# A change to a kernel

A Trainium2 kernel in raw Bass. Each change is traced through the code before it is run; then its result is given, and at the end why.

## The inputs

From the reference program:

~~~python
D_MODEL = 1024
BATCH = 1
SEQ = 512
DEPTH = 2
CHUNK = 64
Q_BLOCK = 128
PLE_DIM = 256
EPS = 1e-6
NEG_INF = -1e30
SGU_WIDTH = 512
SGU_GROUPS = 4
SGU_GROUP_DIM = SGU_WIDTH // SGU_GROUPS
SGU_BLOCK = 128
POOL_WINDOWS = (2, 4, 8, 16)
POOL_WIDTH = 512
POOL_GROUPS = len(POOL_WINDOWS)
POOL_GROUP_DIM = POOL_WIDTH // POOL_GROUPS
MLA_HEADS = 4
MLA_NOPE = 128
MLA_ROPE = 64
MLA_QK = MLA_NOPE + MLA_ROPE
MLA_V = 128
MLA_WIDTH = MLA_HEADS * MLA_V
MLA_Q_RANK = 256
MLA_KV_RANK = 128
ROPE_THETA = 10000.0
SB_HEADS = 4
SB_HEAD_DIM = 128
SB_WIDTH = SB_HEADS * SB_HEAD_DIM
N_BRANCH = 4
IN_SIZES = (SGU_WIDTH, SGU_WIDTH, SGU_WIDTH,
            POOL_WIDTH, POOL_WIDTH,
            MLA_Q_RANK, MLA_KV_RANK, MLA_ROPE, MLA_WIDTH,
            SB_WIDTH, SB_WIDTH, SB_WIDTH, SB_WIDTH,
            N_BRANCH * D_MODEL)
N_IN = sum(IN_SIZES)
kernel_name = 'hybrid_gated_parallel_streaming_block'
~~~

The reference program's inputs, by name, type and shape:

~~~text
x: float32 [1, 512, 1024]
p: float32 [2, 1, 512, 256]
positions: int32 [1, 512]
norm_g: float32 [2, 1024]
w_in: float32 [2, 1024, 9664]
ln_v_g: float32 [2, 512]
ln_v_b: float32 [2, 512]
sgu_w: float32 [2, 4, 128, 128]
sgu_b: float32 [2, 4, 128]
w_a_out: float32 [2, 512, 1024]
pool_w: float32 [2, 4, 128, 128]
pool_scale: float32 [2, 512]
w_b_out: float32 [2, 512, 1024]
cq_norm_g: float32 [2, 256]
w_uq: float32 [2, 256, 768]
ckv_norm_g: float32 [2, 128]
w_ukv: float32 [2, 128, 1024]
q_norm_g: float32 [2, 192]
k_norm_g: float32 [2, 192]
w_c_out: float32 [2, 512, 1024]
w_d_out: float32 [2, 512, 1024]
w_o: float32 [2, 1024, 1024]
w_ple: float32 [2, 256, 1024]
ple_norm_g: float32 [2, 1024]
w_ple_gate: float32 [2, 1024, 1024]
~~~

## The kernel

This version passes the check below. Parts that the changes do not touch are left out, as marked.

~~~python
from contextlib import ExitStack
import numpy as np
import concourse.bass as bass
from concourse import mybir
F32 = mybir.dt.float32
F32R = mybir.dt.float32r
BF16 = mybir.dt.bfloat16
I32 = mybir.dt.int32
ALU = mybir.AluOpType
ACT = mybir.ActivationFunctionType
AXIS_X = mybir.AxisListType.X
P = 128
D_MODEL, SEQ, DEPTH = 1024, 512, 2
KD = D_MODEL // P
TB = SEQ // P
G = 4
PLE = 256
ROPE = 64
HALF = ROPE // 2
QK = P + ROPE
EPS = 1e-6
NEG = -1e30
# ... lines 23 to 26 left out
LAT = 448
# ... lines 28 to 34 left out
RING = 4
# ... lines 36 to 57 left out
def columns(*parts):
    made, at = {}, 0
    for name, width in parts:
        made[name] = slice(at, at + width)
# ... lines 62 to 71 left out
ROW_AT = {3: 0, 2: 512, 0: 896, 1: 1024}
# ... lines 73 to 75 left out
MERGE_BANKS = (4, 5, 6, 0, 1, 2, 3, 7)
# ... lines 77 to 80 left out
ROUND = 12582912.0
def after(n):
    assert n >= 0
    return n + 1
class Steps:
    def __init__(self, done):
        self.done, self.n = done, 0
    def next(self):
        self.n += 1
        return self.n
def build(nc, x_in, p_in, pos_in, w_in, par_in, rows_in, const_in, out):
    ctx = ExitStack()
    with ctx:
        def sb(name, shape, dt=F32):
            return ctx.enter_context(nc.sbuf_tensor(name, shape, dt))
        K = 1024
        CH = 8 * P * 4
        ARENA = 85 * K
        WIDE = G * SEQ
# ... lines 100 to 104 left out
        w_hi_t = [sb(f"w_hi{s}", [P, 8, P], F32R) for s in range(RING)]
        ident = sb("ident", [P, P])
        ones = sb("ones", [P, P])
# ... lines 108 to 113 left out
        cs_tok = sb("cs_tok", [P, TB, 2, HALF])
# ... lines 115 to 120 left out
        gain_d = sb("gain_d", [P, 2 * ROPE])
        ring_at = (nc.sbuf_base + 127) // 128 * 128
        sb("arena", [P, (RING * CH + ARENA + 96) // 4])
        arena_at = ring_at + RING * CH
        def at(name, offset, shape, dt=F32, base=arena_at):
            return nc.alloc_sbuf_tensor_at(name, shape, dt, offset=base + offset)
# ... lines 127 to 133 stand in the diff
            assert o <= stop * K <= ARENA, (items, o)
            return made
        act_hi = at("act_hi", 0, [P, 2 * WIDE], F32R, act_at)
        act_lo = at("act_lo", 2 * WIDE * 4, [P, 2 * WIDE], F32R, act_at)
# ... lines 138 to 140 left out
        n_sq, n_acc, n_r = plan(24, 32, ("n_sq", [2, SEQ], F32), ("n_acc", [SEQ], F32), ("n_r", [SEQ], F32))
# ... lines 142 to 147 left out
        lat_t, krs, r_b, n_t, xh = plan(
            58, 79, ("lat_t", [TB, 3 * P], F32), ("krs", [TB, 2, HALF], F32), ("r_b", [SEQ], F32),
            ("n_t", [2, SEQ], F32), ("xh", [TB, SEQ], F32))
        (lat_sq,) = plan(71, 77, ("lat_sq", [TB, 3 * P], F32))
        near = plan(58, 64, ("pool_hi0", [SEQ], F32R), ("pool_lo0", [SEQ], F32R), ("pool_hi1", [SEQ], F32R))
        near += plan(69, 71, ("pool_lo1", [SEQ], F32R))
# ... lines 154 to 166 stand in the diff
            36, 60, *[(n, [PAIR, SEQ], F32R) for n in ("kn_hi", "kn_lo", "qn_hi", "qn_lo")],
            *[(n, [SEQ], F32R) for n in ("kr_hi", "kr_lo", "qr_hi", "qr_lo")])
        k_sq, q_sq = plan(36, 46, ("k_sq", [TB, PAIR, P], F32), ("q_sq", [TB, PAIR, QK], F32))
        k_tok, q_tok, k_rot, q_rot = plan(
            60, 72, ("k_tok", [TB, PAIR, P], F32), ("q_tok", [TB, PAIR, P], F32),
            ("k_rot", [TB, PAIR, 2, HALF], F32), ("q_rot", [TB, PAIR, 2, HALF], F32))
# ... lines 173 to 192 left out
        ps = ctx.enter_context(nc.psum_tensor("ps", [P, 8 * 512], F32))
        def bank(b, n=512):
            return ps[:, b * 512:b * 512 + n]
        def banks(b, n, width):
            return ps[:, b * 512:(b + n) * 512].rearrange("p (b c) -> p b c", b=n)[:, :, 0:width]
        def sem(name):
            return ctx.enter_context(nc.semaphore(name))
        def sems(names):
            return [sem(n) for n in names.split()]
        x_loaded = [sem(f"x_loaded{d}") for d in range(KD)]
        pos_loaded, par_loaded, const_loaded, rows_loaded, p_loaded, out_stored = sems(
            "pos_loaded par_loaded const_loaded rows_loaded p_loaded out_stored")
        first_hi_made, first_lo_made, last_half = sems("first_hi_made first_lo_made last_half")
        raw_loaded = [sem(f"raw_loaded{s}") for s in range(RING)]
# ... lines 207 to 214 stand in the diff
            "gain_diag gain_ready gain_taken windows_made h_scaled h_hi_made h_made")
        lat_squared, lat_var, lat_root, lat_scaled, lat_taken, lat_ready, lat_hi_made, lat_made = sems(
            "lat_squared lat_var lat_root lat_scaled lat_taken lat_ready lat_hi_made lat_made")
        ln_var, ln_root, ln_taken, ln_scaled, vn_hi_made, ln_made = sems(
            "ln_var ln_root ln_taken ln_scaled vn_hi_made ln_made")
        bx_hi_made, bx_made, v_ready, v_hi_made, v_made = sems("bx_hi_made bx_made v_ready v_hi_made v_made")
        w_ready, pool_hi_made, pool_made, p_ready, pooled, bz_tanh, b_made, b_hi_made, act_b_made = sems(
            "w_ready pool_hi_made pool_made p_ready pooled bz_tanh b_made b_hi_made act_b_made")
        mix_ready, mix_taken, krr_made = sems("mix_ready mix_taken krr_made")
        k_ready, k_squared, q_squared, q_taken, qk_var, qk_root, k_made, q_rotated = sems(
            "k_ready k_squared q_squared q_taken qk_var qk_root k_made q_rotated")
        t_ready, t_hi_made, t_made = sems("t_ready t_hi_made t_made")
        s_ready, s_max, exp_made, p_made, pt_ready, pt_hi_made, pt_made, oc_ready, oc_gated, oc_hi_made, act_c_made = sems(
            "s_ready s_max exp_made p_made pt_ready pt_hi_made pt_made oc_ready oc_gated oc_hi_made act_c_made")
        gb_tanh, yb_ready, yb_taken, cz_tanh, cz_taken = sems("gb_tanh yb_ready yb_taken cz_tanh cz_taken")
        dv_hi_made, dv_made, dq_made, dk_hi_made, dk_made = sems("dv_hi_made dv_made dq_made dk_hi_made dk_made")
        z_ready, z_masked, z_log, past_made, a_exp, at_ready, a_made, a_split, od_ready, od_gated, od_hi_made, act_d_made = sems(
            "z_ready z_masked z_log past_made a_exp at_ready a_made a_split od_ready od_gated od_hi_made act_d_made")
        az_tanh, az_taken, a_gated, a_hi_made, act_a_made, dz_tanh, dz_taken = sems(
            "az_tanh az_taken a_gated a_hi_made act_a_made dz_tanh dz_taken")
        g_tanh, y_ready, y_taken, m_done = sems("g_tanh y_ready y_taken m_done")
        x_moved, ple_hx_made, o_squared, o_summed, o_split, o_total, o_root, o_inv, p_split = sems(
            "x_moved ple_hx_made o_squared o_summed o_split o_total o_root o_inv p_split")
        e_ready, e_taken, gate_scaled, gate_tanh, x_made = sems("e_ready e_taken gate_scaled gate_tanh x_made")
        block = ctx.enter_context(nc.Block())
        def col(l, name, i=0):
            c = l * PARAMS + PC[name].start + i
            return par[:, c:c + 1]
# ... lines 243 to 247 left out
        def tile(t, i, n=SEQ):
            return t[:, i * n:(i + 1) * n]
        def number(l, name):
            return l * CHUNKS + AT[name]
# ... lines 252 to 254 left out
        def done(l, name):
            return slot_done[number(l, name) % RING]
        def low_made(c):
            if 0 < c < RING:
                return first_lo_made, after(c)
            return w_lo_made, after(c - (RING - 1) if c else 0)
# ... lines 261 to 300 left out
        loaded_at, so_far = {}, [0] * RING
# ... lines 302 to 307 left out
        def _(sync):
            def load(l, name):
# ... lines 310 to 312 left out
                for to, part in gathered(l, name):
                    sync.dma_start(to, part).then_inc(raw_loaded[c % RING], 16)
            def load_x(d):
                sync.dma_start(tile(x, d), x_in[:, d * SEQ:(d + 1) * SEQ]).then_inc(x_loaded[d], 16)
            load_x(0)
# ... lines 318 to 324 stand in the diff
                load(0, f"lat{i}")
                load_x(2 * i)
# ... lines 327 to 333 stand in the diff
                    if name == ROWS_BY:
                        if l:
                            sync.wait_ge(*end_of(l - 1, "wo7"))
                        sync.dma_start(rows[:], rows_in[l].partition_broadcast(P)).then_inc(rows_loaded, 16)
# ... lines 338 to 352 left out
        def _(pool):
            for l in range(DEPTH):
                for name in ORDER:
# ... lines 356 to 359 left out
                    pool.wait_ge(w_hi_made, after(c))
                    if c == 0:
                        pool.tensor_tensor(w_lo_t[0][:, 4:8, :], w_raw_t[0][:, 4:8, :],
                                           w_hi_t[0][:, 4:8, :].bitcast(F32), ALU.subtract).then_inc(w_lo_made, 1)
# ... lines 364 to 371 left out
                    if l == 0:
                        pool.wait_ge(consts_made, after(0))
# ... lines 374 to 379 left out
        def _(pe):
            def chunk(l, name):
                c = number(l, name)
                pe.wait_ge(*low_made(c))
                return w_hi_t[c % RING], w_lo_t[c % RING]
# ... lines 385 to 388 left out
            def project(l, name, b):
                w_hi, w_lo = chunk(l, name)
                for k in range(KD):
# ... lines 392 to 413 stand in the diff
                        s = slice(k * SEQ + t * P, k * SEQ + (t + 1) * P)
                        if l and k == 0 and name.startswith("lat"):
                            pe.wait_ge(x_moved, after((l - 1) * KD + 4 + t))
# ... lines 417 to 422 stand in the diff
                    pe.wait_ge(ones_made, after(0))
                else:
                    pe.wait_ge(gate_scaled, after(l * KD - 1))
                for t in range(TB):
                    last = pe.matmul(ps[:, 7 * 512 + t:7 * 512 + t + 1], tile(n_acc, t, P), ones[:, 0:1], start=True,
                                     stop=True)
                last.then_inc(n_total, 1)
            def rope_rows(l):
# ... lines 431 to 440 stand in the diff
                    pe.matmul(ps[:, 7 * 512:7 * 512 + P], ones[:], ones[:], start=True, stop=True)
            def windows(l, g, b):
                m = tile(window, g, BAND)
                o = b * 512
                ch = slice(g * P, (g + 1) * P)
                pe.matmul(ps[:, o + PAD:o + BAND], bx_hi[:, 0, ch], m[:, PAD:BAND], start=True, stop=False,
# ... lines 447 to 458 left out
            def pool_product(l, g, b):
                w_hi, w_lo = w_hi_t[number(l, "vp") % RING], w_lo_t[number(l, "vp") % RING]
                pe.wait_ge(pool_made, after(l * G + g))
                last = mm3(bank(b), w_hi[:, G + g, :], w_lo[:, G + g, :], pool_hi[g][:], pool_lo[g][:])
                last.then_inc(done(l, "vp") if g == G - 1 else p_ready, 1)
# ... lines 464 to 472 stand in the diff
                pe.wait_ge(n_diag, after(l))
                pe.wait_ge(lat_taken, after(l))
                pe.matmul(bank(0), ones_r[:], n_hi[:], start=True, stop=False)
                pe.matmul(bank(0), ones_r[:], n_lo[:], start=False, stop=True).then_inc(rb_ready, 1)
                project_rows(l, "av2", 2, hx_hi, hx_lo, 4)
# ... lines 478 to 492 left out
                w_hi, w_lo = chunk(l, "vp")
                pe.wait_ge(lat_made, after(l * 3))
                for t in range(TB):
                    pe.wait_ge(bx_made, after(l * TB + t))
                    mm3(bank(t), tile(ckvn_hi, t, P), tile(ckvn_lo, t, P), w_hi[:, 0:G, :],
                        w_lo[:, 0:G, :]).then_inc(v_ready, 1)
# ... lines 499 to 513 left out
                w_hi, w_lo = chunk(l, "mix")
                pe.wait_ge(ln_made, after(l * TB + TB - 1))
                for g, b in enumerate(MIX_BANKS):
# ... lines 517 to 521 left out
                    last.then_inc(mix_ready if g < G - 1 else done(l, "mix"), 1)
# ... lines 523 to 527 left out
            def branch_b(l, d, b, before, n):
# ... lines 529 to 537 left out
                last.then_inc(done(l, f"yb{d // 2}") if d % 2 else yb_ready, 1)
            def scores(n):
# ... lines 540 to 545 left out
                for b in (3, 2, 0, 1):
                    keys = (b + 1) * P
                    for q, k in ((qr_hi, kr_hi), (qr_hi, kr_lo), (qr_lo, kr_hi)):
                        for h in range(PAIR):
                            s = 3 * h * 512 + ROW_AT[b]
                            at_ = slice(h * ROPE, (h + 1) * ROPE)
# ... lines 552 to 564 left out
            def attend(n, head, b):
                pe.wait_ge(pt_made, after(n))
                at_ = (G + head) * SEQ
# ... lines 568 to 573 left out
            def pair_c(l, p):
                d, head, n, lp = 4 * p, PAIR * p, l * G + PAIR * p, l * 2 + p
                w_hi, w_lo = chunk(l, f"kq{p}")
# ... lines 577 to 737 left out
            def tail(l):
# ... lines 739 to 747 left out
                out_product(l, "wo0", 0, KD - 1, w0).then_inc(done(l, "wo0"), 1)
                out_product(l, "wo1", 1, KD - 1, w1).then_inc(done(l, "wo1"), 1)
                for d in range(2, KD):
# ... lines 751 to 755 left out
                    last.then_inc(done(l, f"wo{d}"), 1)
                pe.wait_ge(p_split, after(l))
                for d in range(KD):
                    if d % 4 == 0:
                        w_hi, w_lo = chunk(l, f"ple{d // 4}")
# ... lines 761 to 767 left out
                    last.then_inc(done(l, f"ple{d // 4}") if d % 4 == 3 else e_ready, 1)
# ... lines 769 to 772 left out
                for d in range(KD):
# ... lines 774 to 779 left out
                    if l + 1 == DEPTH and d == KD - 1:
                        w_hi, w_lo = chunk(l, f"gate{d}")
                        for u, b in enumerate((7, 3)):
# ... lines 783 to 786 left out
                            last.then_inc(done(l, f"gate{d}") if u else last_half, 1)
# ... lines 788 to 798 left out
        def _(act):
            made = [0]
            def weights_up_to(l, name, ahead=0):
                stop = min(number(l, name) + ahead + 1, DEPTH * CHUNKS)
                for c in range(made[0], stop):
                    s, n = c % RING, width(ORDER[c % CHUNKS])
                    act.wait_ge(raw_loaded[s], loaded_at[c])
                    act.activation(w_hi_t[s][:, 0:n, :], w_raw_t[s][:, 0:n, :], ACT.Copy).then_inc(w_hi_made, 1)
                made[0] = max(made[0], stop)
            def gained(l, d):
                act.activation(tile(act_hi, d), tile(x, d), ACT.Copy, scale=col(l, "norm", d)).then_inc(hx_hi_made, 1)
                if l or d > 1:
                    act.wait_ge(n_summed, after(l * KD + d - 2))
                act.activation(n_sq[:, d % 2, :], tile(x, d), ACT.Square).then_inc(n_squared, 1)
            act.dma_start(par[:], par_in).then_inc(par_loaded, 16)
            for to, part in gathered(0, "lat0"):
                act.dma_start(to, part).then_inc(raw_loaded[0], 16)
            act.wait_ge(par_loaded, 16)
            for d in range(KD):
                act.wait_ge(x_loaded[d], 16)
                if d:
                    gained(0, d)
# ... lines 821 to 827 stand in the diff
                if d in (1, 3, 5):
                    weights_up_to(0, f"lat{d // 2 + 1}")
            def front(l):
# ... lines 831 to 848 left out
                weights_up_to(l, "av3")
                act.wait_ge(*end_of(l, "av1"))
# ... lines 851 to 865 stand in the diff
                act.wait_ge(*end_of(l, "av3"))
                weights_up_to(l, "bx2")
# ... lines 868 to 871 left out
                def norm_high(t):
                    act.wait_ge(ln_scaled, after(l * TB + t))
                    act.activation(vn_hi[:, t, :], xh[:, t, :], ACT.Copy).then_inc(vn_hi_made, 1)
# ... lines 875 to 881 left out
                for t in range(TB):
                    act.activation(bx_hi[:, t, :], bank(t), ACT.Copy, scale=sm("r", t)).then_inc(bx_hi_made, 1)
                for u, (o, gain) in enumerate(((ckvn_hi[:], col(l, "ckv")), (cqn_hi[:, 0, :], col(l, "cq", 0)),
                                               (cqn_hi[:, 1, :], col(l, "cq", 1)))):
                    act.wait_ge(lat_ready, after(l * 3 + u))
                    act.activation(o, bank(4 + u), ACT.Copy, scale=gain).then_inc(lat_hi_made, 1)
# ... lines 888 to 894 left out
                for t in range(TB):
                    act.wait_ge(v_ready, after(l * TB + t))
                    act.activation(by_head(act_hi[:, WIDE:2 * WIDE], t), bank(t).rearrange("p (h c) -> p h c", h=G),
                                   ACT.Copy).then_inc(v_hi_made, 1)
                for g in range(G):
                    act.wait_ge(w_ready, after(l * G + (g if g < 2 else G - 1)))
                    act.activation(pool_hi[g][:], bank(WINDOW_BANKS[g]), ACT.Copy).then_inc(pool_hi_made, 1)
# ... lines 902 to 905 left out
                for g in range(G):
# ... lines 907 to 910 left out
                    act.activation(tile(pooled_t, g), bank(2 + g), ACT.Copy, scale=sm("pool_gain", g)).then_inc(
                        pooled, 1)
                def b_high(g):
                    act.wait_ge(b_made, after(l * G + g))
                    act.activation(tile(act_hi, g), bank(BZ_BANKS[g]), ACT.Copy).then_inc(b_hi_made, 1)
# ... lines 916 to 940 left out
            def keys_high(n, h):
                act.wait_ge(pt_ready, after(n))
                sc = 3 * h * 512
                for a, b in PIECES:
                    act.activation(pt_hi[:, a:b], ps[:, sc + a:sc + b], ACT.Copy).then_inc(pt_hi_made, 1)
# ... lines 946 to 950 left out
            def out_high(n, head, b):
                act.wait_ge(oc_gated, after(n))
                act.activation(tile(act_hi, G + head), bank(b), ACT.Copy).then_inc(oc_hi_made, 1)
# ... lines 954 to 1005 left out
            def heads_d(l):
                for i in range(4):
                    act.wait_ge(*end_of(l, f"dv{i}"))
                    if i == 3:
                        for t in range(TB):
                            act.activation(by_head(d_hi[:], t), bank(t).rearrange("p (h c) -> p h c", h=G),
                                           ACT.Copy).then_inc(dv_hi_made, 1)
# ... lines 1013 to 1018 left out
                for head in range(G):
                    n = l * G + head
                    magnitudes, exps = [], []
                    for k, (a, b) in enumerate(PIECES):
                        act.wait_ge(z_masked, after(n * 3 + k))
                        act.activation(z_s[:, a:b], ps[:, a:b], ACT.Abs).then_inc(act_step, 1)
                        magnitudes.append(own.next())
                    for (a, b), k in zip(PIECES, magnitudes):
                        act.wait_ge(act_step, k)
                        act.activation(z_s[:, a:b], z_s[:, a:b], ACT.Exp, scale=-1.0).then_inc(act_step, 1)
                        exps.append(own.next())
                    for (a, b), k in zip(PIECES, exps):
                        act.wait_ge(act_step, k)
# ... lines 1032 to 1046 left out
                    act.activation(tile(act_hi, head), bank(6), ACT.Copy).then_inc(a_hi_made, 1)
# ... lines 1048 to 1052 left out
                    for a, b in PIECES:
                        act.activation(s_hi[:, a:b], ps[:, a:b], ACT.Copy).then_inc(a_made, 1)
# ... lines 1055 to 1063 left out
                    act.activation(tile(d_hi, head), bank(3), ACT.Copy).then_inc(od_hi_made, 1)
# ... lines 1065 to 1081 left out
            def tail(l):
# ... lines 1083 to 1089 left out
                for d in range(KD):
# ... lines 1091 to 1094 left out
                    act.activation(e[:, d, :], bank(4 + d % 2), ACT.Copy).then_inc(e_taken, 1)
# ... lines 1096 to 1099 left out
                for d in range(KD + 1):
# ... lines 1101 to 1107 left out
                            act.activation(t, t, ACT.Tanh, scale=0.5).then_inc(gate_tanh, 1)
                    elif d < KD:
                        act.wait_ge(gate_scaled, after(n0 + d))
                        act.activation(o_t[:, d % 2, :], o_t[:, d % 2, :], ACT.Tanh, scale=0.5).then_inc(gate_tanh, 1)
                        weights_up_to(l, f"gate{d}", 3)
            own = Steps(act_step)
            own.next()
            for l in range(DEPTH):
                front(l)
                for p in range(G // PAIR):
                    pair_c(l, p)
                heads_d(l)
                merge(l)
                tail(l)
        @block.vector
        def _(dve):
            step = Steps(dve_step)
            def settle(op):
                op.then_inc(dve_step, 1)
                dve.wait_ge(dve_step, step.next())
            def low(o, src, hi_part):
                return dve.tensor_tensor(o, src, hi_part.bitcast(F32), ALU.subtract)
            def gained_low(o, src, gain, hi_part):
                return dve.scalar_tensor_tensor(o, src, gain, hi_part.bitcast(F32), ALU.mult, ALU.subtract)
            def gained(l, d):
                n = l * KD + d
                dve.wait_ge(hx_hi_made, after(n))
                gained_low(tile(act_lo, d), tile(x, d), col(l, "norm", d), tile(act_hi, d)).then_inc(hx_made, 1)
                dve.wait_ge(n_squared, after(n))
                if d == 0:
                    dve.tensor_copy(n_acc[:], n_sq[:, 0, :]).then_inc(n_summed, 1)
# ... lines 1139 to 1144 stand in the diff
                dve.tensor_copy(keep[:], c_st[:, CC["keep"]])
                settle(dve.tensor_tensor(mask_d[:], c_st[:, CC["mask_d"]], c_st[:, CC["ident"]], ALU.subtract))
                dve.tensor_scalar(mask_d[:], mask_d[:], -1.0, -NEG, ALU.add, ALU.mult).then_inc(consts_made, 1)
                dve.wait_ge(consts_made, after(0))
            def window_tables():
# ... lines 1150 to 1162 left out
                    dve.scalar_tensor_tensor(tile(window, g, BAND), band[:, g, :], 1.0 / (2 << g), e_pad[:], ALU.mult,
                                             ALU.subtract)
                settle(dve.tensor_tensor(edge[:], edge[:], over(e_pad[:, 0:PAD], [P, G, PAD], 1), ALU.subtract))
# ... lines 1166 to 1212 stand in the diff
                    n_var, 1)
                dve.wait_ge(n_var, after(l))
                dve.tensor_scalar(sm("eps_v"), sm("v"), EPS, None, ALU.mult)
# ... lines 1216 to 1229 stand in the diff
                dve.scalar_tensor_tensor(sm("lat_sum", TB, TB), sm("lat_sum", TB, TB), 1.0 / P, sm("eps_v"), ALU.mult,
                                         ALU.add).then_inc(lat_var, 1)
                dve.wait_ge(lat_root, after(l))
                settle(dve.reciprocal(sm("lat_inv"), sm("lat_root")))
                lat = banks(0, TB, LAT)
                dve.tensor_tensor(lat_t[:, :, 0:2 * P], lat[:, :, 0:2 * P], over(sm("lat_inv", 0, TB), [P, TB, 2 * P], 2),
                                  ALU.mult)
                dve.tensor_tensor(lat_t[:, :, 2 * P:3 * P], lat[:, :, 2 * P:3 * P],
                                  over(sm("lat_inv", TB, TB), [P, TB, P], 2), ALU.mult)
                dve.tensor_tensor(krs[:].rearrange("p t a c -> p t (a c)"), lat[:, :, 3 * P:LAT],
                                  over(sm("r"), [P, TB, ROPE], 2), ALU.mult).then_inc(lat_taken, 1)
                dve.wait_ge(lat_taken, after(l))
                flat = krs[:].rearrange("p t a c -> p (t a c)")
# ... lines 1243 to 1250 stand in the diff
                        if k > 1:
                            dve.wait_ge(h_made, after(l * KD + k - 2))
                        dve.scalar_tensor_tensor(n_t[:, k % 2, :], tile(x, k), col(l, "norm", k), r_b[:], ALU.mult,
                                                 ALU.mult).then_inc(h_scaled, 1)
                    if k:
                        dve.wait_ge(h_hi_made, after(l * KD + k - 1))
# ... lines 1257 to 1265 stand in the diff
                dve.wait_ge(*end_of(l, "av3"))
                for t in range(TB):
# ... lines 1268 to 1273 left out
                dve.tensor_tensor(sm("ln_root"), mv[:, :, 1], sm("eps_v"), ALU.add).then_inc(ln_var, 1)
# ... lines 1275 to 1281 left out
                def norm_scaled(t):
                    settle(dve.tensor_tensor(xh[:, t, :], xh[:, t, :], rows[:, 0, :], ALU.mult))
                    dve.tensor_tensor(xh[:, t, :], xh[:, t, :], rows[:, 1, :], ALU.add).then_inc(ln_scaled, 1)
# ... lines 1285 to 1293 left out
                for t in range(TB):
                    dve.wait_ge(bx_hi_made, after(l * TB + t))
                    gained_low(bx_lo[:, t, :], bank(t), sm("r", t), bx_hi[:, t, :]).then_inc(bx_made, 1)
                for u, (o, h, gain) in enumerate((
                        (ckvn_lo[:], ckvn_hi[:], col(l, "ckv")),
                        (cqn_lo[:, 0, :], cqn_hi[:, 0, :], col(l, "cq", 0)),
                        (cqn_lo[:, 1, :], cqn_hi[:, 1, :], col(l, "cq", 1)))):
                    dve.wait_ge(lat_hi_made, after(l * 3 + u))
# ... lines 1302 to 1307 stand in the diff
                    dve.tensor_tensor(q_cos[:], over(cos, full, 2), over(gain_row[:, 0], full, 1), ALU.mult)
                    dve.tensor_tensor(q_sin[:, :, 0, :], sin, over(gain_row[:, 0, 0], part, 1), ALU.mult)
                    dve.scalar_tensor_tensor(q_sin[:, :, 1, :], sin, -1.0, over(gain_row[:, 0, 1], part, 1), ALU.mult,
                                             ALU.mult)
                    settle(dve.tensor_tensor(krs[:], krs[:], over(gain_row[:, 1], full, 1), ALU.mult))
                    dve.tensor_tensor(krr[:], krs[:], over(cos, full, 2), ALU.mult)
                    dve.tensor_tensor(k_swap[:, :, 1, :], krs[:, :, 0, :], sin, ALU.mult)
                    settle(dve.scalar_tensor_tensor(k_swap[:, :, 0, :], krs[:, :, 1, :], -1.0, sin, ALU.mult, ALU.mult))
                    dve.tensor_tensor(krr[:], krr[:], k_swap[:], ALU.add).then_inc(krr_made, 1)
# ... lines 1317 to 1325 left out
                def b_low(g):
                    dve.wait_ge(b_hi_made, after(l * G + g))
                    low(tile(act_lo, g), bank(BZ_BANKS[g]), tile(act_hi, g)).then_inc(act_b_made, 1)
                for t in range(TB):
                    dve.wait_ge(v_hi_made, after(l * TB + t))
                    low(by_head(act_lo[:, WIDE:2 * WIDE], t), bank(t).rearrange("p (h c) -> p h c", h=G),
                        by_head(act_hi[:, WIDE:2 * WIDE], t)).then_inc(v_made, 1)
# ... lines 1333 to 1349 left out
                for g, b in enumerate(MIX_BANKS):
# ... lines 1351 to 1354 left out
                    dve.tensor_tensor(mix_t[:, g, :].rearrange("p (t s) -> p t s", t=TB),
                                      bank(b).rearrange("p (t s) -> p t s", t=TB),
                                      over(rows[:, 2, g * P:(g + 1) * P], [P, TB, P], 1), ALU.add).then_inc(mix_taken, 1)
# ... lines 1358 to 1360 left out
            def branch_b(l, d, b):
# ... lines 1362 to 1366 left out
                dve.scalar_tensor_tensor(merged[:, d, :], th_b[:, d % 2, :], 1.0, bank(b), ALU.add, ALU.mult).then_inc(
# ... lines 1368 to 1396 left out
            def gate_c(n, b):
                dve.wait_ge(cz_tanh, after(n))
                dve.scalar_tensor_tensor(sz_c[:], sz_c[:], 1.0, bank(b), ALU.add, ALU.mult).then_inc(cz_taken, 1)
                dve.wait_ge(cz_taken, after(n))
            def branch_c(n, head, b):
# ... lines 1402 to 1404 left out
                low(tile(act_lo, G + head), bank(b), tile(act_hi, G + head)).then_inc(act_c_made, 1)
# ... lines 1406 to 1468 left out
            def heads_d(l):
# ... lines 1470 to 1475 left out
                for head in range(G):
                    n = l * G + head
                    for k, blocks in enumerate(GROUPS):
                        dve.wait_ge(z_ready, after(n * 3 + k))
                        for b in blocks:
                            own = ps[:, ROW_AT[b] + b * P:ROW_AT[b] + (b + 1) * P]
# ... lines 1482 to 1515 left out
            def merge(l):
# ... lines 1517 to 1522 left out
                for i in range(KD // 2):
                    at_ = [MERGE_BANKS[(12 * i + u) % 8] for u in range(12)]
# ... lines 1525 to 1647 left out
    return np.stack([np.stack(c, 1) for c in chunks])
def constants():
    row, col = np.arange(P)[:, None], np.arange(P)[None, :]
# ... lines 1651 to 1653 left out
    freq = (np.float32(10000.0) ** (-np.arange(half, dtype=np.float32) / np.float32(half))).astype(np.float32)
    parts = dict(
        ident=(row == col), ones=np.ones((P, P)), negtri=-1.0 * (row >= col), neg_i=NEG * (row == col),
# ... lines 1657 to 1660 left out
        freq=np.concatenate([freq, freq, np.zeros(P - ROPE, np.float32)])[:, None])
    return np.concatenate([np.asarray(parts[k], np.float32) for k in CC], 1)
# ... lines 1663 to 1690 left out
~~~

## The check

Each version is built for the chip and then run in the instruction-level simulator with its race detector on. The run must end, and the outputs must be finite and agree with the reference within bounds. A version can fail by a data race, a semaphore race, a deadlock, NaN or inf, wrong values, a read of memory that it has not written, or a refusal by the build. The simulator fills memory that was never written with NaN and refuses most reads of bytes that still belong to an earlier tile.

## Change 1, to the kernel above

~~~diff
--- before.py
+++ after.py
@@ -127,7 +127,7 @@
         w_raw_t = [at(f"w_raw{s}", s * CH, [P, 8, P], F32, ring_at) for s in range(RING)]
         w_lo_t = [at(f"w_lo{s}", s * CH, [P, 8, P], F32R, ring_at) for s in range(RING)]
         def plan(start, stop, *items):
-            made, o = [], start * K
+            made, o = [], int(start * K)
             for name, shape, dt in items:
                 made.append(at(name, o, [P, *shape], dt))
                 o += -(-int(np.prod(shape)) * 4 // 32) * 32
@@ -154,13 +154,12 @@
         far = plan(0, 8, *[(f"pool_{part}{g}", [SEQ], F32R) for g in (2, 3) for part in ("hi", "lo")])
         pool_hi, pool_lo = near[0::2] + far[0::2], near[1::2] + far[1::2]
         (krr,) = plan(83, 84, ("krr", [TB, 2, HALF], F32))
-        pos_i, ang, turns, freq = plan(0, 7, ("pos_i", [SEQ], I32), ("ang", [SEQ], F32), ("turns", [SEQ], F32),
-                                       ("freq", [G + 1], F32))
+        pos_i, pos_f, freq = plan(22, 23, ("pos_i", [TB], I32), ("pos_f", [TB], F32), ("freq", [G + 1], F32))
+        ang, turns, freq_b = plan(22.5, 24, ("ang", [TB, HALF], F32), ("turns", [TB, HALF], F32), ("freq_b", [P], F32))
         c_st, e_pad, u_pad, edge = plan(
             16, 22, ("c_st", [CONSTS], F32), ("e_pad", [BAND], F32), ("u_pad", [PAD + BAND], F32),
             ("edge", [G, PAD], F32))
         (band,) = plan(79, 82, ("band", [G, BAND], F32))
-        (cs_t,) = plan(22, 24, ("cs_t", [SEQ], F32))
         (merged,) = plan(0, 16, ("merged", [KD, SEQ], F32))
         (mix_t,) = plan(16, 24, ("mix_t", [G, SEQ], F32))
         kn_hi, kn_lo, qn_hi, qn_lo, kr_hi, kr_lo, qr_hi, qr_lo = plan(
@@ -207,8 +206,8 @@
         slot_done = [sem(f"slot_done{s}") for s in range(RING)]
         w_hi_made, w_lo_made, mix_lo_made, mix_hi_kept = sems("w_hi_made w_lo_made mix_lo_made mix_hi_kept")
         dve_step, act_step = sems("dve_step act_step")
-        ones_made, consts_made, rope_args, rope_sines, cs_ready, cs_taken = sems(
-            "ones_made consts_made rope_args rope_sines cs_ready cs_taken")
+        ones_made, consts_made, rope_args, rope_sines, freq_made, freq_ready = sems(
+            "ones_made consts_made rope_args rope_sines freq_made freq_ready")
         hx_hi_made, hx_made, n_squared, n_summed, n_total, n_var, n_root, n_diag, rb_ready, rb_made = sems(
             "hx_hi_made hx_made n_squared n_summed n_total n_var n_root n_diag rb_ready rb_made")
         gain_diag, gain_ready, gain_taken, windows_made, h_scaled, h_hi_made, h_made = sems(
@@ -318,7 +317,7 @@
             sync.wait_ge(par_loaded, 16)
             load_x(1)
             load(0, "lat1")
-            sync.wait_ge(n_squared, after(0))
+            sync.wait_ge(hx_hi_made, after(0))
             load_x(2)
             load_x(3)
             for i in range(2, 4):
@@ -327,7 +326,7 @@
                 load_x(2 * i + 1)
             load(0, "av0")
             sync.dma_start(freq[:], const_in[:, CC["inv_win"].start:CONSTS]).then_inc(pos_loaded, 16)
-            sync.dma_start(pos_i[:], pos_in.partition_broadcast(P)).then_inc(pos_loaded, 16)
+            sync.dma_start(pos_i[:], pos_in.rearrange("(t p) -> p t", p=P)).then_inc(pos_loaded, 16)
             sync.dma_start(c_st[:], const_in).then_inc(const_loaded, 16)
             for l in range(DEPTH):
                 for name in ORDER:
@@ -392,22 +391,12 @@
                     last = mm3(bank(b), w_hi[:, k, :], w_lo[:, k, :], tile(h_hi, k), tile(h_lo, k), k == 0,
                                k == KD - 1)
                 last.then_inc(done(l, name), 1)
-            def project_rows(l, name, i, hi, lo, b, n=SEQ, between=None):
-                if number(l, name):
-                    w_hi, w_lo = chunk(l, name)
-                else:
-                    w_hi, w_lo = w_hi_t[0], w_lo_t[0]
+            def project_rows(l, name, i, hi, lo, b, n=SEQ):
+                w_hi, w_lo = chunk(l, name)
                 v_hi = w_hi[:].rearrange("p (k s) c -> p k (s c)", k=2)
                 v_lo = w_lo[:].rearrange("p (k s) c -> p k (s c)", k=2)
                 for u in range(2):
                     k = 2 * i + u
-                    if u and between:
-                        between(l)
-                    if number(l, name) == 0:
-                        if u:
-                            pe.wait_ge(*low_made(0))
-                        else:
-                            pe.wait_ge(first_lo_made, after(0))
                     if name.startswith("lat"):
                         pe.wait_ge(hx_made, after(l * KD + k))
                     for t in range(TB):
@@ -417,6 +406,33 @@
                         last = mm3(bank(b + t, n), hi[:, s], lo[:, s], v_hi[:, u, 0:n], v_lo[:, u, 0:n], k == 0,
                                    k == KD - 1)
                 last.then_inc(done(l, name), 1)
+            def first_rows(c):
+                w_hi, w_lo = w_hi_t[c], w_lo_t[c]
+                v_hi = w_hi[:].rearrange("p (k s) c -> p k (s c)", k=2)
+                v_lo = w_lo[:].rearrange("p (k s) c -> p k (s c)", k=2)
+                for u in range(2):
+                    k = 2 * c + u
+                    if c == 3 and u:
+                        norm_sums(0)
+                    at_ = [slice(k * SEQ + t * P, k * SEQ + (t + 1) * P) for t in range(TB)]
+                    pe.wait_ge(hx_hi_made, after(k))
+                    if c == 0 and u == 0:
+                        pe.wait_ge(first_hi_made, after(0))
+                    else:
+                        pe.wait_ge(w_hi_made, after(c))
+                    for t in range(TB):
+                        pe.matmul(bank(t, LAT), act_hi[:, at_[t]], v_hi[:, u, 0:LAT], start=k == 0, stop=False)
+                    if c == 0 and u == 0:
+                        pe.wait_ge(first_lo_made, after(0))
+                    else:
+                        pe.wait_ge(*low_made(c))
+                    for t in range(TB):
+                        pe.matmul(bank(t, LAT), act_hi[:, at_[t]], v_lo[:, u, 0:LAT], start=False, stop=False)
+                    pe.wait_ge(hx_made, after(k))
+                    for t in range(TB):
+                        last = pe.matmul(bank(t, LAT), act_lo[:, at_[t]], v_hi[:, u, 0:LAT], start=False,
+                                         stop=k == KD - 1)
+                last.then_inc(done(0, f"lat{c}"), 1)
             def norm_sums(l):
                 pe.wait_ge(n_summed, after(l * KD + KD - 1))
                 if l == 0:
@@ -431,10 +447,8 @@
                 pe.wait_ge(gain_diag, after(l))
                 pe.matmul(bank(2, P), ones[:], gain_d[:], start=True, stop=True).then_inc(gain_ready, 1)
                 if l == 0:
-                    pe.wait_ge(rope_sines, after(0))
-                    for t in range(TB):
-                        last = pe.transpose(ps[:, 512 + t * P:512 + (t + 1) * P], tile(cs_t, t, P), ident[:])
-                    last.then_inc(cs_ready, 1)
+                    pe.wait_ge(freq_made, after(0))
+                    pe.transpose(bank(1, P), freq_b[:], ident[:]).then_inc(freq_ready, 1)
             def wake():
                 pe.wait_ge(ones_made, after(0))
                 for _ in range(18):
@@ -464,9 +478,12 @@
             def front(l):
                 hx_hi, hx_lo = act_hi, act_lo
                 for i in range(4):
-                    if i == 3 and l:
+                    if l == 0:
+                        first_rows(i)
+                        continue
+                    if i == 3:
                         norm_sums(l)
-                    project_rows(l, f"lat{i}", i, hx_hi, hx_lo, 0, LAT, norm_sums if i == 3 and l == 0 else None)
+                    project_rows(l, f"lat{i}", i, hx_hi, hx_lo, 0, LAT)
                 pe.wait_ge(n_var, after(l))
                 project_rows(l, "av0", 0, hx_hi, hx_lo, 4)
                 project_rows(l, "av1", 1, hx_hi, hx_lo, 4)
@@ -821,7 +838,6 @@
                 else:
                     act.activation(tile(act_hi, 0), tile(x, 0), ACT.Copy, scale=col(0, "norm", 0)).then_inc(hx_hi_made, 1)
                     act.wait_ge(raw_loaded[0], loaded_at[0])
-                    act.activation(w_hi_t[0][:, 0:4, :], w_raw_t[0][:, 0:4, :], ACT.Copy).then_inc(first_hi_made, 1)
                     act.activation(w_hi_t[0][:, 4:8, :], w_raw_t[0][:, 4:8, :], ACT.Copy).then_inc(w_hi_made, 1)
                     made[0] = 1
                     act.activation(n_sq[:, 0, :], tile(x, 0), ACT.Square).then_inc(n_squared, 1)
@@ -851,15 +867,13 @@
                 weights_up_to(l, "bx0")
                 act.wait_ge(rb_ready, after(l))
                 act.activation(r_b[:], bank(0), ACT.Copy).then_inc(rb_made, 1)
-                if l == 0:
-                    act.wait_ge(rope_args, after(0))
-                    act.activation(cs_t[:], turns[:], ACT.Sin).then_inc(act_step, 1)
-                    act.wait_ge(act_step, 1)
-                    act.activation(cs_t[HALF:ROPE, :], ang[HALF:ROPE, :], ACT.Sin).then_inc(rope_sines, 1)
-                    act.wait_ge(rope_sines, after(0))
                 for k in range(KD):
                     act.wait_ge(h_scaled, after(l * KD + k))
                     act.activation(tile(h_hi, k), n_t[:, k % 2, :], ACT.Copy).then_inc(h_hi_made, 1)
+                    if k == 4 and l == 0:
+                        act.wait_ge(rope_args, after(0))
+                        act.activation(cs_tok[:, :, 0, :], turns[:], ACT.Sin)
+                        act.activation(cs_tok[:, :, 1, :], ang[:], ACT.Sin).then_inc(rope_sines, 1)
                     if k == 3:
                         act.wait_ge(*end_of(l, "av2"))
                         weights_up_to(l, "bx1")
@@ -1139,6 +1153,8 @@
                 else:
                     dve.wait_ge(n_summed, after(n - 1))
                     dve.tensor_tensor(n_acc[:], n_acc[:], n_sq[:, d % 2, :], ALU.add).then_inc(n_summed, 1)
+            def over(t, shape, axis):
+                return t.unsqueeze(axis).broadcast_to(shape)
             def constants_taken():
                 dve.wait_ge(const_loaded, 16)
                 dve.tensor_copy(ident[:], c_st[:, CC["ident"]])
@@ -1166,47 +1182,39 @@
                 flat = edge[:].rearrange("p g c -> p (g c)")
                 settle(dve.tensor_copy(edge_hi[:], flat))
                 low(edge_lo[:], flat, edge_hi[:]).then_inc(windows_made, 1)
-            def rope_turns():
-                dve.wait_ge(pos_loaded, 32)
-                settle(dve.tensor_copy(turns[:], pos_i[:]))
-                settle(dve.tensor_scalar(ang[:], turns[:], freq[:, G:G + 1], None, ALU.mult))
-                settle(dve.tensor_scalar(turns[:], ang[:], float(1 / (2 * np.pi)), None, ALU.mult))
-                settle(dve.tensor_scalar(turns[:], turns[:], ROUND, None, ALU.add))
+            def rope_angles():
+                settle(dve.tensor_copy(pos_f[:], pos_i[:]))
+                dve.wait_ge(freq_ready, after(0))
+                full = [P, TB, HALF]
+                settle(dve.tensor_tensor(ang[:], over(pos_f[:], full, 2), over(bank(1, HALF), full, 1), ALU.mult))
+                settle(dve.tensor_scalar(turns[:], ang[:], float(1 / (2 * np.pi)), ROUND, ALU.mult, ALU.add))
                 settle(dve.tensor_scalar(turns[:], turns[:], ROUND, None, ALU.subtract))
-            def rope_rest():
                 for part in TWO_PI:
                     settle(dve.scalar_tensor_tensor(ang[:], turns[:], -part, ang[:], ALU.mult, ALU.add))
-            def rope_arguments():
                 settle(dve.tensor_scalar(ang[:], ang[:], PI_IN, -PI_IN, ALU.min, ALU.max))
-                settle(dve.tensor_scalar(turns[:], ang[:], -1.0, None, ALU.mult))
-                settle(dve.tensor_tensor(turns[:], turns[:], ang[:], ALU.max))
+                settle(dve.scalar_tensor_tensor(turns[:], ang[:], -1.0, ang[:], ALU.mult, ALU.max))
                 dve.tensor_scalar(turns[:], turns[:], -1.0, float(np.pi / 2), ALU.mult, ALU.add).then_inc(rope_args, 1)
             dve.memset(eps[:], EPS)
             dve.memset(ones[:], 1.0).then_inc(ones_made, 1)
             dve.wait_ge(ones_made, after(0))
             dve.tensor_copy(ones_r[:], ones[:])
-            dve.wait_ge(par_loaded, 16)
-            dve.wait_ge(hx_hi_made, after(0))
-            gained_low(tile(act_lo, 0), tile(x, 0), col(0, "norm", 0), tile(act_hi, 0)).then_inc(hx_made, 1)
+            dve.wait_ge(raw_loaded[0], loaded_at[0])
+            dve.tensor_copy(w_hi_t[0][:, 0:4, :], w_raw_t[0][:, 0:4, :]).then_inc(first_hi_made, 1)
             dve.wait_ge(first_hi_made, after(0))
             low(w_lo_t[0][:, 0:4, :], w_raw_t[0][:, 0:4, :], w_hi_t[0][:, 0:4, :]).then_inc(first_lo_made, 1)
-            dve.wait_ge(n_squared, after(0))
-            dve.tensor_copy(n_acc[:], n_sq[:, 0, :]).then_inc(n_summed, 1)
-            for d in range(1, KD):
-                if d % 2 == 0:
+            dve.wait_ge(par_loaded, 16)
+            for d in range(KD):
+                if d and d % 2 == 0:
                     i = d // 2
                     dve.wait_ge(w_hi_made, after(i))
                     low(w_lo_t[i][:], w_raw_t[i][:], w_hi_t[i][:]).then_inc(first_lo_made, 1)
                 gained(0, d)
-            rope_turns()
             def gain_rows(l):
                 dve.tensor_scalar(gain_d[:, 0:ROPE], ident[:, 0:ROPE], col(l, "qr"), None, ALU.mult)
                 dve.tensor_scalar(gain_d[:, ROPE:P], ident[:, 0:ROPE], col(l, "kr"), None, ALU.mult).then_inc(
                     gain_diag, 1)
                 dve.tensor_scalar(sm("pool_gain"), par[:, l * PARAMS + PC["pool"].start:l * PARAMS + PC["pool"].stop],
                                   0.5, None, ALU.mult)
-            def over(t, shape, axis):
-                return t.unsqueeze(axis).broadcast_to(shape)
             def front(l):
                 dve.wait_ge(n_total, after(l))
                 dve.tensor_scalar(sm("v"), ps[:, 7 * 512:7 * 512 + TB], 1.0 / D_MODEL, EPS, ALU.mult, ALU.add).then_inc(
@@ -1216,14 +1224,14 @@
                 if l == 0:
                     constants_taken()
                     gain_rows(0)
+                    dve.wait_ge(pos_loaded, 32)
+                    dve.tensor_scalar(freq_b[:], ones[:], freq[:, G:G + 1], None, ALU.mult).then_inc(freq_made, 1)
                 dve.wait_ge(n_root, after(l))
                 settle(dve.reciprocal(sm("r"), sm("root")))
                 settle(dve.tensor_tensor(n_r[:].rearrange("p (t s) -> p t s", t=TB), over(ident[:], [P, TB, P], 1),
                                          over(sm("r"), [P, TB, P], 2), ALU.mult))
                 settle(dve.tensor_copy(n_hi[:], n_r[:]))
                 low(n_lo[:], n_r[:], n_hi[:]).then_inc(n_diag, 1)
-                if l == 0:
-                    rope_rest()
                 dve.wait_ge(lat_squared, after(l))
                 dve.scalar_tensor_tensor(sm("lat_sum", 0, TB), sm("lat_sum", 0, TB), 1.0 / (2 * P), sm("eps_v"),
                                          ALU.mult, ALU.add)
@@ -1243,8 +1251,6 @@
                 settle(dve.tensor_tensor(n_t[:, 0, 0:TB * ROPE], flat, flat, ALU.mult))
                 settle(dve.tensor_reduce(sm("kr_sum"), n_t[:, 0, 0:TB * ROPE].rearrange("p (t c) -> p t c", t=TB),
                                          AXIS_X, ALU.add))
-                if l == 0:
-                    rope_arguments()
                 dve.wait_ge(rb_made, after(l))
                 for k in range(KD + 1):
                     if k < KD:
@@ -1257,9 +1263,7 @@
                         low(tile(h_lo, k - 1), n_t[:, (k - 1) % 2, :], tile(h_hi, k - 1)).then_inc(h_made, 1)
                     if k == 3:
                         if l == 0:
-                            dve.wait_ge(cs_ready, after(0))
-                            dve.tensor_copy(cs_tok[:].rearrange("p t a c -> p t (a c)"),
-                                            bank(1).rearrange("p (t c) -> p t c", t=TB)[:, :, 0:ROPE])
+                            rope_angles()
                         dve.wait_ge(gain_ready, after(l))
                         dve.tensor_copy(gain_row[:].rearrange("p q a c -> p (q a c)"), bank(2, P)).then_inc(
                             gain_taken, 1)
@@ -1302,6 +1306,8 @@
                     gained_low(o, bank(4 + u), gain, h).then_inc(lat_made, 1)
                 def rope_tables():
                     dve.wait_ge(h_made, after(l * KD + KD - 1))
+                    if l == 0:
+                        dve.wait_ge(rope_sines, after(0))
                     cos = cs_tok[:, :, 0, :]
                     sin = cs_tok[:, :, 1, :]
                     full, part = [P, TB, 2, HALF], [P, TB, HALF]
~~~

### Trace

1. The diff, hunk by hunk.
- `plan` casts its start to int.
- `pos_i`, `ang`, `turns` and `freq` shrink and move to 22–24 KiB; `pos_f` and `freq_b` are new, `cs_t` goes.
- Semaphores `cs_ready`, `cs_taken` become `freq_made`, `freq_ready`.
- Sync waits on `hx_hi_made`, not `n_squared`, before `load_x(2)`.
- `pos_i` is loaded token by partition.
- PE: `project_rows` loses its layer-0 cases; `first_rows` is added on banks 0–3; `rope_rows` does one transpose into bank 1; `front` dispatches.
- ACT: the 0:4 copy of `w_hi_t[0]` goes; the two Sins move into the k loop, write `cs_tok`, and an `act_step` increment and its wait go.
- DVE: `over` moves up; the rope functions become `rope_angles`; DVE makes `w_hi_t[0][:, 0:4, :]`; `freq_b` is written in `front`; the `cs_tok` copy goes; `rope_tables` waits `rope_sines`.

2. Space. `pos_i` at 22528, `pos_f` at 22560, `freq` at 22592, ending at 22624, below 23552. `plan(22.5, 24)` starts at 23040; three items of 512 bytes end at 24576 = 24 KiB, so `o <= stop * K` holds. No overlap with the first group, with `c_st` (16–22) or with `n_sq` (from 24). `mix_t` covers 16–24 later; the order of the mix writes against `rope_tables` is partly left out, but DVE's new wait on `rope_sines` covers ACT's reads once passed.

3. Loads. Does the strided position load give the right element? `pos_in` is rank 1, since its old `partition_broadcast(P)` filled `[P, SEQ]`. `"(t p) -> p t"` gives `[P, 4]`, token t*128+p, matching `pos_i`. Its last dim is not contiguous; the Trainium skill calls that one descriptor per element, 512 here, a cost and not a fault. The sync wait needs only ACT's first activation, which needs x0 and par, both issued earlier. No cycle.

4. Chunk 0 weights. DVE waits `raw_loaded[0], loaded_at[0]`, copies 0:4, waits `first_hi_made`, then `low` overwrites the aliased raw bytes 0:4. ACT reads raw 4:8 only; Pool overwrites 4:8 after `w_hi_made` >= 1. The halves are disjoint. Could a later load into slot 0 meet DVE's wait? Slot reuse is tied to `slot_done`, whose first increment follows PE's `first_hi_made` wait, so DVE has passed by then; the wait inside `load` is left out.

5. `first_rows`. c=0, u=0: waits `hx_hi_made` 1, `first_hi_made` 1, `first_lo_made` 1, `hx_made` 1. c=0, u=1: `w_hi_made` 1 covers 4:8, and `low_made(0)` is `w_lo_made` 1 from Pool. c=1: `w_hi_made` 2, supplied at ACT d=1; `first_lo_made` 2, supplied by DVE at d=2. c=3: `w_hi_made` 4 at ACT d=5, `first_lo_made` 4 at DVE d=6. `norm_sums(0)` waits `n_summed` 8, which DVE reaches without PE. DVE's d=2 needs `w_hi_made` 2, which ACT gives at d=1 before its own d=2. No cycle here.

6. Accumulation. Each bank t gets `start` only on its first k=0 matmul and `stop` on its last at k=7. Four open groups sit in four banks, so no `first_mm` clears another's bits under the Trainium skill's PSUM page. The three products are hi·hi, hi·lo, lo·hi over 448 columns, within one bank.

7. Norm squares. ACT d=0 squares into `n_sq[:, 0]`; DVE `gained(0, 0)` copies it and gives `n_summed` 1; ACT at d=2 waits for `n_summed` 1 before reusing the slot. Ordered.

8. Rope values. `freq_b[p, j]` = freq[p], written after `pos_loaded` 32. Transposed, every partition of bank 1 holds freq by column, and `bank(1, HALF)` is the 32 frequencies. `ang` has one PSUM input and one SBUF input, legal for DVE. The fused multiply-add with `ROUND` still rounds to an integer. `turns` becomes |ang|, then pi/2 − |ang|, so Sin gives cos in index 0 and sin in index 1 as `rope_tables` reads. `settle` stands between dependent DVE steps.

9. Rope order. DVE at k=3 waits `freq_ready`, which needs `freq_made` (early in `front`) and PE reaching `rope_rows`. ACT waits `rope_args` at k=4 after writing its `h_hi`; DVE issues `rope_angles` in its k=3 trip, whose earlier waits need `h_hi_made` only up to 3. ACT's k=3 wait is on PE's av2. PE no longer waits on ACT's Sins. DVE's bank 1 read is before `gain_taken`, as the old one was. The exact place of the `rope_rows` call is left out; no cycle appears.

10. The removed ACT block. It held `act.activation(cs_t[:], turns[:], ACT.Sin).then_inc(act_step, 1)` and `act.wait_ge(act_step, 1)`. Who else counted that increment? The ACT body has `own = Steps(act_step)` and then a bare `own.next()`, which sets `own.n` to 1 with no instruction behind it. That call stood for the removed increment. Is it edited? The ACT hunk is `-851,15 +867,13`, leaving an offset of 14, and the next hunk is `-1139 +1153`, also 14, with nothing between. The bare call stays.

11. Its effect, counted as if `heads_d` were the first user. PIECES match the three z groups (`n * 3 + k`). Three Abs raise `act_step` to 1, 2, 3, while `magnitudes` records 2, 3, 4. Exp 0 waits 2, met; it raises the value to 4. Exp 1 waits 3, then raises it to 5. Exp 2 waits 4, then raises it to 6. `exps` records 5, 6, 7. The third loop waits 5, 6, then 7, and only six increments exist.

12. Could something supply the seventh? The instruction in that loop is partly left out (after `act.wait_ge(act_step, k)`); `z_log` exists as its likely signal. If it did add to `act_step`, each would also advance `own` and keep the deficit of one. If `pair_c` uses `own`, a wait on its newest step hangs there even earlier. No printed line on another engine increments `act_step`. With ACT stopped, `z_log` stays short, DVE and PE stop behind it, Pool stops on `w_hi_made`, and sync runs out of ring slots.

13. Weighing. The weight split, first-row products, angle layout and memory moves close on printed lines. The count of `act_step` against `own` is off by one on every schedule, and no race or bad value is found ahead of it. The forecast is a hang of ACT on an `act_step` value never reached; the residual doubt is only in left-out lines.

Verdict before the run: it deadlocks (chance of passing: 4 in 100).

### Result

The version was refused by the build.

~~~text
ValueError: Your last dimension for pos_in ap.ap=[[1, 128], [128, 4]] isn't contiguous! This results in O(n) DMAs for 1 element each. Fix or silence with `dma_start(..., allow_slow_non_contiguous=True)` or `with nc.allow_non_contiguous_dma(reason=...)`, which add [1, 1] padding
  line 1693, in kernel: build(nc, *aps, out)
  line 306, in build: @block.sync
  line 329, in _: sync.dma_start(pos_i[:], pos_in.rearrange("(t p) -> p t", p=P)).then_inc(pos_loaded, 16)
~~~

## Trying a fix

The build refuses `pos_in.rearrange("(t p) -> p t", p=P)` in sync: its access pattern [[1, 128], [128, 4]] puts a step of 128 on the last dimension, four separate elements for each of 128 partitions. The change introduced this load; trace step 3 took it for a mere cost. Unless it opts out as the message names, a repair must read `pos_in` contiguously and still give token t*128+p on partition p. The old broadcast does the first; multiplying each block of 128 by `ident` and summing does the second, exactly, without more PE work. The two wide tiles take 0-4 KiB, inside the old 0-7 KiB plan. Step 10's bare `own.next()` is mended too: it counts the removed `act_step` increment. The other changed load, `freq`, keeps its source pattern and needs nothing.

~~~diff
--- before.py
+++ after.py
@@ -155,5 +155,6 @@
         pool_hi, pool_lo = near[0::2] + far[0::2], near[1::2] + far[1::2]
         (krr,) = plan(83, 84, ("krr", [TB, 2, HALF], F32))
-        pos_i, pos_f, freq = plan(22, 23, ("pos_i", [TB], I32), ("pos_f", [TB], F32), ("freq", [G + 1], F32))
+        pos_i, pos_w = plan(0, 4, ("pos_i", [SEQ], I32), ("pos_w", [SEQ], F32))
+        pos_f, freq = plan(22, 22.5, ("pos_f", [TB], F32), ("freq", [G + 1], F32))
         ang, turns, freq_b = plan(22.5, 24, ("ang", [TB, HALF], F32), ("turns", [TB, HALF], F32), ("freq_b", [P], F32))
         c_st, e_pad, u_pad, edge = plan(
@@ -327,5 +328,5 @@
             load(0, "av0")
             sync.dma_start(freq[:], const_in[:, CC["inv_win"].start:CONSTS]).then_inc(pos_loaded, 16)
-            sync.dma_start(pos_i[:], pos_in.rearrange("(t p) -> p t", p=P)).then_inc(pos_loaded, 16)
+            sync.dma_start(pos_i[:], pos_in.partition_broadcast(P)).then_inc(pos_loaded, 16)
             sync.dma_start(c_st[:], const_in).then_inc(const_loaded, 16)
             for l in range(DEPTH):
@@ -1126,5 +1127,4 @@
                         weights_up_to(l, f"gate{d}", 3)
             own = Steps(act_step)
-            own.next()
             for l in range(DEPTH):
                 front(l)
@@ -1184,5 +1184,4 @@
                 low(edge_lo[:], flat, edge_hi[:]).then_inc(windows_made, 1)
             def rope_angles():
-                settle(dve.tensor_copy(pos_f[:], pos_i[:]))
                 dve.wait_ge(freq_ready, after(0))
                 full = [P, TB, HALF]
@@ -1227,4 +1226,8 @@
                     dve.wait_ge(pos_loaded, 32)
                     dve.tensor_scalar(freq_b[:], ones[:], freq[:, G:G + 1], None, ALU.mult).then_inc(freq_made, 1)
+                    settle(dve.tensor_copy(pos_w[:], pos_i[:]))
+                    pos_blocks = pos_w[:].rearrange("p (t s) -> p t s", t=TB)
+                    settle(dve.tensor_tensor(pos_blocks, pos_blocks, over(ident[:], [P, TB, P], 1), ALU.mult))
+                    settle(dve.tensor_reduce(pos_f[:], pos_blocks, AXIS_X, ALU.add))
                 dve.wait_ge(n_root, after(l))
                 settle(dve.reciprocal(sm("r"), sm("root")))
~~~

The position load is again the one that the build accepted, and the diagonal sum gives `pos_f` the same [P, TB] values. All three new DVE steps are settled and finish before `n_diag`, so before the old tiles at 0-6 KiB were last used. `pos_f` and `freq` end at 22592, below 23040. With the bare call gone, `own` matches `act_step`. The remaining risk is the earlier use of 22-24 KiB beside left-out tiles, or a left-out lifetime at 0-4 KiB. Chance of passing: 80 in 100.

The patched version passed the check.

The run confirms that the build accepts the broadcast load and that the summed positions give right values; the patched version was not run on a chip. The patch cures the fault for the check. It gives up the token-by-partition load and the small `pos_i`, and adds a multiply and a reduce on DVE. Deleting `own.next()` was not tested alone, so the run does not prove the hang. The lifetimes at 0-4 KiB and at 22-24 KiB rested partly on left-out lines.

## Why change 1 failed

The rule comes from the build's message: in raw Bass, unless the code opts out, by the argument or the `with` block that the message names, the last dimension of a DMA's access pattern must not have a step above 1 with a count above 1. The Trainium skill's DMA page gives the cost of a non-contiguous last dimension, one descriptor per element. Before the change, `partition_broadcast(P)` kept the positions contiguous in the last dimension.

The bare `own.next()` has its own rule, read from the code and not from a run: a counter that numbers an engine's increments has to advance once per increment.

On a chip. The build refuses this version, so no program exists and nothing reaches a chip.

The trace in hindsight. Step 3 went wrong. It met the right line, said "Its last dim is not contiguous" and counted 512 descriptors, then closed with "a cost and not a fault". It assumed that the builder accepts a costly pattern, though the check counts build refusals as failures.

Steps 10 to 13 ranked a later fault first. The refusal comes while the kernel is built, before any semaphore can be waited on. Step 13 also put the residual doubt only in left-out lines, which is false: the refused line is printed in the diff. The reading of the code in steps 10 and 11 holds: the bare `own.next()` was still in the failing version, and with the `act_step` increment removed it leaves `own` one ahead. The hang itself was not run. The patched version does not have that fault.

Step 1 has a small slip with no effect on the result: `freq` moves but does not shrink, since it is `[G + 1]` on both sides of the diff.

To carry over. When a change reshapes the DRAM side of a `dma_start`, write out its `[step, count]` pairs. If, in raw Bass as here, the last pair has step above 1 and count above 1, and no opt-out is given, expect this builder to refuse it, before weighing any run-time fault.
